# Feed-forward up-projection: one more Strassen–Winograd channel pair, activation sums taken from raw transposes, precomputed down-weight sums moved elsewhere

A Trainium2 kernel in Tile, reviewed for correctness before it was run.

## The reference

~~~python
import math
import jax, jax.numpy as jnp
from jax import lax
import numpy as np
D_MODEL = 1024
BATCH = 1
SEQ = 512
DEPTH = 2
HEAD_DIM = 64
A_GROUPS = ((128, 1), (512, 4), (2048, 16))
A_HEADS_PER_GROUP = 4
A_HEADS = A_HEADS_PER_GROUP * len(A_GROUPS)
A_WIDTH = A_HEADS * HEAD_DIM
B_HEADS = D_MODEL // HEAD_DIM
B_WIDTH = B_HEADS * HEAD_DIM
N_A = DEPTH // 2
N_B = DEPTH - N_A
D_FF = 2816
CONV_W = 3
ROPE_DIM = HEAD_DIM // 4
ROPE_THETA = 500000.0
BLK = 128
EPS = 1e-6
NEG = -1e30
kernel_name = "yoco_dilated_fox_convffn_trunk"
def rms_norm(x, g):
    x32 = x.astype(jnp.float32)
    y = x32 * lax.rsqrt(jnp.mean(x32 * x32, axis=-1, keepdims=True) + EPS)
    return (y * g.astype(jnp.float32)).astype(x.dtype)
def rope_tables(T):
    pos = jnp.arange(T, dtype=jnp.float32)
    inv = ROPE_THETA ** (-jnp.arange(0, ROPE_DIM, 2, dtype=jnp.float32) / ROPE_DIM)
    ang = pos[:, None] * inv[None, :]
    return jnp.cos(ang), jnp.sin(ang)
def apply_rope(t, cos, sin):
    half = ROPE_DIM // 2
    c = cos[None, :, None, :].astype(t.dtype)
    s = sin[None, :, None, :].astype(t.dtype)
    x1 = t[..., :half]
    x2 = t[..., half:ROPE_DIM]
    return jnp.concatenate([x1 * c - x2 * s, x2 * c + x1 * s, t[..., ROPE_DIM:]], axis=-1)
def banded_attention(q, k, v, n_back):
    N, L, H, D = q.shape
    nb = L // BLK
    qb = q.reshape(N, nb, BLK, H, D)
    kb = k.reshape(N, nb, BLK, H, D)
    vb = v.reshape(N, nb, BLK, H, D)
    def with_prev(t):
        prev = jnp.pad(t[:, :-1], ((0, 0), (1, 0), (0, 0), (0, 0), (0, 0)))
        return jnp.concatenate([prev, t], axis=2)
    kc, vc = with_prev(kb), with_prev(vb)
    s = jnp.einsum('nbqhd,nbkhd->nbhqk', qb, kc).astype(jnp.float32) * (D ** -0.5)
    rel = (jnp.arange(BLK)[:, None] + BLK) - jnp.arange(2 * BLK)[None, :]
    band = (rel >= 0) & (rel <= n_back)
    has_prev = (jnp.arange(nb)[:, None, None] > 0) | (jnp.arange(2 * BLK)[None, None, :] >= BLK)
    mask = band[None] & has_prev
    s = jnp.where(mask[None, :, None], s, NEG)
    m = jnp.max(s, axis=-1, keepdims=True)
    p = jnp.exp(s - m)
    l = jnp.sum(p, axis=-1, keepdims=True)
    o = jnp.einsum('nbhqk,nbkhd->nbqhd', (p / l).astype(v.dtype), vc)
    lse = (m + jnp.log(l))[..., 0]
    return o.reshape(N, L, H, D), lse.transpose(0, 1, 3, 2).reshape(N, L, H)
def dilated_mixer(xn, w_qkv, w_o, cos, sin):
    B, T, _ = xn.shape
    qkv = xn @ w_qkv
    q, k, v = jnp.split(qkv, 3, axis=-1)
    q = apply_rope(q.reshape(B, T, A_HEADS, HEAD_DIM), cos, sin)
    k = apply_rope(k.reshape(B, T, A_HEADS, HEAD_DIM), cos, sin)
    v = v.reshape(B, T, A_HEADS, HEAD_DIM)
    G = A_HEADS_PER_GROUP
    outs, lses = [], []
    for g, (window, r) in enumerate(A_GROUPS):
        L = T // r
        Lp = -(-L // BLK) * BLK
        def gather(t):
            t = t[:, :, g * G:(g + 1) * G].reshape(B, L, r, G, HEAD_DIM)
            t = t.transpose(0, 2, 1, 3, 4).reshape(B * r, L, G, HEAD_DIM)
            return jnp.pad(t, ((0, 0), (0, Lp - L), (0, 0), (0, 0)))
        o, lse = banded_attention(gather(q), gather(k), gather(v), window // r)
        o = o[:, :L].reshape(B, r, L, G, HEAD_DIM).transpose(0, 2, 1, 3, 4).reshape(B, T, G, HEAD_DIM)
        lse = lse[:, :L].reshape(B, r, L, G).transpose(0, 2, 1, 3).reshape(B, T, G)
        outs.append(o)
        lses.append(lse)
    alpha = jax.nn.softmax(jnp.stack(lses, axis=0), axis=0)
    o = jnp.concatenate([outs[g] * alpha[g][..., None].astype(outs[g].dtype)
                         for g in range(len(A_GROUPS))], axis=2)
    return o.reshape(B, T, A_WIDTH) @ w_o
def fox_mixer(xn, w_q, w_o, k, v, c):
    B, T, _ = xn.shape
    q = (xn @ w_q).reshape(B, T, B_HEADS, HEAD_DIM)
    c_t = c.transpose(0, 2, 1)
    scale = HEAD_DIM ** -0.5
    outs = []
    for i in range(T // BLK):
        q0, q1 = i * BLK, (i + 1) * BLK
        s = jnp.einsum('bqhd,bkhd->bhqk', q[:, q0:q1], k[:, :q1]).astype(jnp.float32) * scale
        s = s + (c_t[:, :, q0:q1, None] - c_t[:, :, None, :q1])
        causal = jnp.arange(q0, q1)[:, None] >= jnp.arange(q1)[None, :]
        s = jnp.where(causal, s, NEG)
        p = jax.nn.softmax(s, axis=-1).astype(v.dtype)
        outs.append(jnp.einsum('bhqk,bkhd->bqhd', p, v[:, :q1]))
    o = jnp.concatenate(outs, axis=1)
    return o.reshape(B, T, B_WIDTH) @ w_o
def conv_ffn(xn, w_up, cw, cb, w_down):
    a = xn @ w_up
    T = a.shape[1]
    ap = jnp.pad(a, ((0, 0), (CONV_W - 1, 0), (0, 0)))
    a = sum(ap[:, j:j + T] * cw[j] for j in range(CONV_W)) + cb
    gate, val = jnp.split(a, 2, axis=-1)
    return (jax.nn.gelu(gate, approximate=True) * val) @ w_down
def setup_inputs(seed: int = 0) -> dict:
    key = jax.random.key(seed)
    ks = jax.random.split(key, 14)
    def nrm(k, shape, fan_in):
        return jax.random.normal(k, shape, jnp.float32) * fan_in ** -0.5
    return {
        "x": jax.random.normal(ks[0], (BATCH, SEQ, D_MODEL), jnp.float32),
        "norm_gains": 1.0 + 0.05 * jax.random.normal(ks[1], (DEPTH, 4, D_MODEL), jnp.float32),
        "w_qkv_a": nrm(ks[2], (N_A, D_MODEL, 3 * A_WIDTH), D_MODEL),
        "w_o_a": nrm(ks[3], (N_A, A_WIDTH, D_MODEL), A_WIDTH),
        "w_q_b": nrm(ks[4], (N_B, D_MODEL, B_WIDTH), D_MODEL),
        "w_o_b": nrm(ks[5], (N_B, B_WIDTH, D_MODEL), B_WIDTH),
        "kv_norm": 1.0 + 0.05 * jax.random.normal(ks[6], (D_MODEL,), jnp.float32),
        "w_kvf": nrm(ks[7], (D_MODEL, 2 * B_WIDTH + B_HEADS), D_MODEL),
        "b_f": 3.0 + 0.5 * jax.random.normal(ks[8], (B_HEADS,), jnp.float32),
        "w_up": nrm(ks[9], (DEPTH, D_MODEL, 2 * D_FF), D_MODEL),
        "conv_w": nrm(ks[10], (DEPTH, CONV_W, 2 * D_FF), CONV_W),
        "conv_b": 0.01 * jax.random.normal(ks[11], (DEPTH, 2 * D_FF), jnp.float32),
        "w_down": nrm(ks[12], (DEPTH, D_FF, D_MODEL), D_FF),
    }
def reference(x, norm_gains, w_qkv_a, w_o_a, w_q_b, w_o_b, kv_norm, w_kvf, b_f,
              w_up, conv_w, conv_b, w_down):
    B, T, _ = x.shape
    cos, sin = rope_tables(T)
    h = x
    k_sh = v_sh = c_sh = None
    for l in range(DEPTH):
        g = norm_gains[l]
        if l < N_A:
            mix = dilated_mixer(rms_norm(h, g[0]), w_qkv_a[l], w_o_a[l], cos, sin)
        else:
            if l == N_A:
                kvf = rms_norm(h, kv_norm) @ w_kvf
                k_sh = kvf[..., :B_WIDTH].reshape(B, T, B_HEADS, HEAD_DIM)
                v_sh = kvf[..., B_WIDTH:2 * B_WIDTH].reshape(B, T, B_HEADS, HEAD_DIM)
                log_f = jax.nn.log_sigmoid((kvf[..., 2 * B_WIDTH:] + b_f).astype(jnp.float32))
                c_sh = jnp.cumsum(log_f, axis=1)
            j = l - N_A
            mix = fox_mixer(rms_norm(h, g[0]), w_q_b[j], w_o_b[j], k_sh, v_sh, c_sh)
        h = h + rms_norm(mix, g[1])
        f = conv_ffn(rms_norm(h, g[2]), w_up[l], conv_w[l], conv_b[l], w_down[l])
        h = h + rms_norm(f, g[3])
    return h
_drawn_inputs = setup_inputs
def setup_inputs(seed=0):
    import zlib
    import numpy as np
    out = dict(_drawn_inputs(seed))
    spreads = {}
    factors = {'conv_b': 4.734}
    for name, (base, spread) in spreads.items():
        noise = np.random.default_rng([zlib.crc32(name.encode()), seed]).standard_normal(out[name].shape)
        drawn = base * np.exp(spread * noise) if base else spread * noise
        out[name] = __import__('jax').numpy.asarray(drawn.astype(out[name].dtype))
    for name, factor in factors.items():
        out[name] = (out[name] * factor).astype(out[name].dtype)
    return out
~~~

## The kernel before

This version passed the check below.

Parts that the change does not touch are left out, as marked.

~~~python
from contextlib import ExitStack
from itertools import chain
import concourse.bass as bass
import concourse.tile as tile
from concourse import mybir
from concourse.masks import make_identity
from concourse._compat import with_exitstack
F32 = mybir.dt.float32
F32R = mybir.dt.float32r
BF16 = mybir.dt.bfloat16
AF = mybir.ActivationFunctionType
ALU = mybir.AluOpType
D = 1024
T = 512
NB = 4
KD = D // 128
HD = 64
DFF = 2816
NF = DFF // 128
EPS = 1e-6
NEG = -1e30
BIG = 3.0e38
PAIRS = range(2, 10)
ND = NF // 2
LAST = 3
class Weights:
    def __init__(self, nc, new_raw, new_pair, pieces):
        self.nc, self.new_raw, self.new_pair, self.pieces = nc, new_raw, new_pair, pieces
        self.ahead, self.ahead_dma = 4, 2
        self.scales, self.keep = {}, {}
        self.raw, self.ready, self.half_done = {}, {}, []
        self.n_dma = self.n_split = self.n_get = 0
    def load(self, n):
        while self.n_dma < min(n, len(self.pieces)):
            raw = self.new_raw(self.n_dma)
            for dst, src in self.pieces[self.n_dma](raw):
                self.nc.sync.dma_start(dst, src)
            self.raw[self.n_dma] = raw
            self.n_dma += 1
    def high(self, minus=False, copy=None):
        if self.n_split < len(self.pieces):
            self.load(self.n_split + 1 + self.ahead_dma)
# ... lines 43 to 55 left out
    def minus(self):
        raw, pair = self.half_done[-1]
        self.nc.scalar.activation(pair[:, 1], raw, AF.Copy, scale=-1.0)
    def low(self, eng=None):
        if self.half_done:
            raw, pair = self.half_done.pop()
# ... lines 62 to 76 left out
    def low_added(self):
        if self.half_done:
# ... lines 79 to 81 left out
            self.n_split += 1
    def high_added(self):
        self.high(True)
        self.low_added()
# ... lines 86 to 88 left out
    def split(self, n):
        while self.n_split < min(n, len(self.pieces)):
            self.high()
            self.low()
    def get(self):
        self.n_get += 1
        self.split(self.n_get + self.ahead - 1)
        return self.ready.pop(self.n_get - 1)
@with_exitstack
def trunk_kernel(ctx, tc, x, norm_gains, w_qkv_a, w_o_a, w_q_b, w_o_b, kv_norm, w_kvf, b_f,
# ... lines 99 to 101 left out
    cst = ctx.enter_context(tc.tile_pool(name="cst", bufs=1))
    p8 = ctx.enter_context(tc.tile_pool(name="p8", bufs=16))
    p4 = ctx.enter_context(tc.tile_pool(name="p4", bufs=10))
    p2 = ctx.enter_context(tc.tile_pool(name="p2", bufs=8))
    sml = ctx.enter_context(tc.tile_pool(name="sml", bufs=6))
    psp = ctx.enter_context(tc.tile_pool(name="psp", bufs=8, space=bass.MemoryType.PSUM))
    def t8(shape, dt=F32, name="t8"):
        return p8.tile(shape, dt, tag="t8", name=name)
    def t4(shape, dt=F32, name="t4"):
        return p4.tile(shape, dt, tag="t4", name=name)
    def t2(shape, dt=F32, name="t2"):
        return p2.tile(shape, dt, tag="t2", name=name)
    def bank(shape, name="bank"):
        return psp.tile(shape, F32, tag="ps", name=name)
    def small(n, name):
        return sml.tile([128, n], F32, tag=name, name=name)
# ... lines 118 to 180 left out
    W = Weights(nc, new_raw, lambda: t8([128, 2, 1024], F32R, name="w"), pieces)
    W.keep.update({first_values + i: None for i in range(4)})
    ctx.enter_context(tc.manual_schedule())
    h = cst.tile([128, NB, D], F32, name="h")
    def load_x(i, *blocks):
        s = slice(i * 512, (i + 1) * 512)
        for b in blocks:
            sp.dma_start(h[:, b, s], xv[b * 128:(b + 1) * 128, s])
    def load_gain(src, name):
        t = t4([128, D], name=name)
        sp.dma_start(t, bass.AP(tensor=src.tensor, offset=src.offset, ap=[[0, 128], [1, D]]))
        return t
    eps_t = cst.tile([128, 1], F32, name="eps_t")
    dve.memset(eps_t, EPS)
    load_x(0, 0)
    g_row = sml.tile([8, 128], F32, tag="grow", name="g_row", bufs=1)
# ... lines 197 to 207 left out
    act.activation(sml.tile([128, 1], F32, tag="sd", name="warm"), eps_t, AF.Sqrt)
    ident = cst.tile([128, 128], F32, name="ident")
# ... lines 210 to 213 left out
    gcol0 = sml.tile([128, 8], F32, tag="gcol0", name="gcol0", bufs=1)
# ... lines 215 to 223 left out
    mask0 = cst.tile([128, 256], F32, name="mask0")
    mask2 = cst.tile([128, 128], F32, name="mask2")
# ... lines 226 to 230 left out
    same = cst.tile([128, 4], F32, name="same")
# ... lines 232 to 239 left out
    W.load(4)
    def mm3(o, ah, al, bh, bl, first, last, shared=False):
        pe.matmul(o, ah, bh, start=first, stop=False, skip_group_check=shared)
        pe.matmul(o, ah, bl, start=False, stop=False, skip_group_check=shared)
        pe.matmul(o, al, bh, start=False, stop=last, skip_group_check=shared)
    def rstd_h(b, between=None):
        ss = small(1, "s1")
        junk = t2([128, D], BF16, name="junk")
# ... lines 248 to 275 left out
    class Mix:
# ... lines 277 to 280 left out
        def part(self, b, n, o, s, last):
# ... lines 282 to 292 left out
            dve.tensor_tensor(m[:, s], o, self.gain[:, s], ALU.mult)
        def add(self, b, parts=(slice(0, D),), done=None):
            _, m, sd, _ = self.st.pop(b)
            r = small(1, "rs")
# ... lines 297 to 301 left out
    def new_xT(name):
        hi = [t8([128, 4, T], F32R, name=f"{name}h{i}") for i in range(2)]
        lo = [t8([128, 4, T], F32R, name=f"{name}l{i}") for i in range(2)]
        return hi, lo
    def transpose_in(b, xn, xT, between=None):
        pts = []
        for i in range(2):
            pt = bank([128, 4, 128], name="xt_ps")
            for k in range(4):
                pe.transpose(pt[:, k, :], xn[:, (4 * i + k) * 128:(4 * i + k + 1) * 128], ident)
            pts.append(pt)
        s = slice(b * 128, b * 128 + 128)
        for i, pt in enumerate(pts):
            if i and between is not None:
                between()
            hi, lo = xT[0][i], xT[1][i]
            act.copy(hi[:, :, s], pt)
            dve.tensor_tensor(lo[:, :, s], pt, hi[:, :, s].bitcast(F32), ALU.subtract)
    def xs(xT, kc, s):
        return xT[0][kc // 4][:, kc % 4, s], xT[1][kc // 4][:, kc % 4, s]
    def feat_mm(w, xT, o, s):
        wh, wl = (t.rearrange("p (k c) -> p k c", k=8) for t in w)
        for kc in range(KD):
            bh, bl = xs(xT, kc, s)
            mm3(o[:, s], wh[:, kc, :], wl[:, kc, :], bh, bl, kc == 0, kc == KD - 1)
    ALL, LO, HI = slice(0, 512), slice(0, 256), slice(256, 512)
    class Proj:
        def __init__(self, KC, R, get_act):
            self.KC, self.R, self.get_act = KC, R, get_act
            self.w, self.banks, self.done = {}, {}, set()
        def weight(self, kc):
            while len(self.w) <= kc:
                self.w[len(self.w)] = W.get()
            return self.w[kc]
        def step(self, kc, b, hf):
            ah, al = self.get_act(kc)
            w = self.weight(kc)
            s = slice(b * 128, b * 128 + 128)
            if kc == 0:
                self.banks[b, hf] = bank([128, 512], name="acc")
            mm3(self.banks[b, hf], ah[:, s], al[:, s], w[0][:, H2[hf]], w[1][:, H2[hf]], kc == 0, kc == self.KC - 1)
        def both(self, kc, b):
            if (kc, b) not in self.done:
                self.done.add((kc, b))
                for hf in range(2):
                    self.step(kc, b, hf)
        def finish(self, bd, ahead, hook=None, after={}):
            n = self.KC - self.R
            if hook is None:
                for kc in range(n):
                    for b in range(NB):
                        self.both(kc, b)
                    self.w[kc] = None
            else:
                self.weight(n - 1)
                for b in range(NB):
                    if b == 2:
                        hook()
                    for kc in range(n):
                        self.both(kc, b)
            for b in range(NB):
                for hf in range(2):
                    for i in range(self.R):
                        if b == 0 and hf == 0:
                            W.ahead = ahead + self.R - i
                        self.step(n + i, b, hf)
                    bd.half(b, hf, hf, self.banks[b, hf])
                    if (b, hf) in after:
                        after[b, hf]()
            W.ahead = 4
    class Boundary:
        order = (0, 1, 2, 3)
        narrow = False
        def __init__(self, gain_mix, gain_next, name):
            self.mix, self.gain_next, self.name = Mix(gain_mix), gain_next, name
            self.xn, self.r = {}, {}
            self.xT = None
        def half(self, i, n, hf, o):
            b = self.order[i]
            self.mix.half(b, n, hf, o)
            if n == 0:
                if i >= 2:
                    self.transpose(self.order[i - 2])
                if i >= 1:
                    self.norm(self.order[i - 1])
            elif i == 3:
                self.mix.add(b, H2)
            else:
                self.mix.add(b)
        def norm(self, b):
            self.r[b] = (rstd_halves if b == self.order[3] else rstd_h)(b)
            self.xn[b] = normed(b, self.r[b], by_half(self.gain_next))
        def transpose(self, b):
            if self.xT is None:
                self.xT = new_xT(self.name)
            transpose_in(b, self.xn.pop(b), self.xT)
    class SharedBoundary(Boundary):
        order = (2, 3, 0, 1)
        def __init__(self, gain_mix, gains, name):
            super().__init__(gain_mix, None, name)
            self.gains = gains
        def half(self, i, n, hf, o):
            b = self.order[i]
            self.mix.half(b, n, hf, o)
            if (i, n) == (3, 0):
                self.transpose(self.order[1], lambda: self.norm(self.order[2]))
            elif n == 0 and i >= 1:
                self.norm(self.order[i - 1])
            if n == 1:
# ... lines 411 to 413 left out
        def norm(self, b):
            self.r[b] = rstd_h(b)
            self.xn[b] = xn = t4([128, D], name="xn")
            dve.tensor_scalar(xn, h[:, b, :], self.r[b], None, ALU.mult)
        def transpose(self, b, later=None):
            if self.xT is None:
                self.xT = new_xT(self.name)
# ... lines 421 to 454 left out
        def sum_high(self, name):
            o, hi, _ = self.split_of(name)
            act.copy(hi, o)
        def sum_low(self, name, added=False):
            o, hi, lo = self.split_of(name)
            if added:
# ... lines 461 to 475 left out
    class Final:
# ... lines 477 to 486 left out
        def part(self, b, n, o, c0):
# ... lines 488 to 490 left out
            if n == 2:
                self.out(b, (slice(0, 256), slice(256, 640), slice(640, D)))
    def first_products(bd, n):
        bd.norm(3)
        outs = [bank([128, T], name="first") for _ in range(n)]
        ws = []
        for i, o in enumerate(outs):
            if i == 1:
                W.ahead -= 1
            ws.append(W.get())
            feat_mm(ws[i], bd.xT, o, LO)
            if i < 2:
                bd.transpose(2 + i)
            if i == 1:
                W.ahead = 2
        for w, o in zip(ws, outs):
            feat_mm(w, bd.xT, o, HI)
        return outs
    def load_conv(l):
        rows = t2([44, 4, 128], name="cv_rows")
        for j in range(3):
            sp.dma_start(rows[:, j, :], conv_w[l, j].rearrange("(c p) -> c p", p=128))
        sp.dma_start(rows[:, 3, :], conv_b[l].rearrange("(c p) -> c p", p=128))
        return rows
    def conv_columns(rows):
# ... lines 516 to 518 left out
        cp = sml.tile([128, 4, 44], F32, tag="conv", name="conv", bufs=1)
        dve.tensor_copy(cp, pc)
        return cp
    def down_sums(pairs, place, queue, lag, behind, steps=False):
        live, n = [], len(pairs)
        def store(i):
            l, j = pairs[i]
            for q, t in enumerate(live[i]):
                queue.dma_start(dT[l][j, :, q * 1024:q * 1024 + 1024], t)
        for i in range(n + lag + behind):
            if i < n:
# ... lines 530 to 535 left out
                sp.dma_start(b[:, 512:1024], r[1, :, 0:512])
            single = steps and i - lag == n - 1
            if single:
                store(i - lag - behind)
            if 0 <= i - lag < n:
                a, b = live[i - lag]
                a0, a1, b0, b1 = a[:, 0:512], a[:, 512:1024], b[:, 0:512], b[:, 512:1024]
                for o, p, m in ((a0, a1, a0), (a1, b0, a1), (b0, b0, a0), (b1, b1, b0)):
                    dve.tensor_tensor(o, p, m, ALU.subtract)
                    if single and o is not b1:
                        yield
            if i >= lag + behind and not single:
                store(i - lag - behind)
            yield
    def down_each(pairs, eng):
        stores = []
        def store():
            for dst, src in stores:
                pool.dma_start(dst, src)
            stores.clear()
        for l, j in pairs:
            store()
            a, b = in_one()
            r = w_down[l][j * 256:j * 256 + 256, :].rearrange("(c p) d -> c p d", p=128)
            sp.dma_start(a, r[0])
            sp.dma_start(b[:, 0:512], r[1, :, 512:1024])
            sp.dma_start(b[:, 512:1024], r[1, :, 0:512])
            yield
            a0, a1, b0, b1 = a[:, 0:512], a[:, 512:1024], b[:, 0:512], b[:, 512:1024]
            for o, p, m in ((a0, a1, a0), (a1, b0, a1), (b0, b0, a0), (b1, b1, b0)):
                store()
                eng.tensor_tensor(o, p, m, ALU.subtract)
                if o is a1:
                    stores.append((dT[l][j, :, 0:1024], a))
                if o is b1:
                    stores.append((dT[l][j, :, 1024:2048], b))
                yield
        store()
        yield
    def in_one():
        t = t8([128, 2, 1024], name="dsums")
        return t[:, 0], t[:, 1]
    def in_two():
        return [t4([128, 1024], name="dsums") for _ in range(2)]
    def ffn(l, bd, cp, nxt, ahead, late):
        hD = tc.dram_tile([NF, 128, T], F32, name="hD")
        sD = tc.dram_tile([ND, 128, 256], F32, name="sD")
        hc = {}
        def biased(c, banks):
            bb = t4([128, 2, T], name="bb")
            for s, ch in ((0, c), (1, NF + c)):
                act.activation(bb[:, s, :], banks[s], AF.Identity, bias=cp[:, 3, ch:ch + 1],
                               scale=cp[:, 2, ch:ch + 1])
            return bb
        def shifted(c, banks, bb, s):
            ps, ch = banks[s], s * NF + c
            for n in (1, 2):
                dve.scalar_tensor_tensor(bb[:, s, n:], ps[:, :T - n], cp[:, 2 - n, ch:ch + 1], bb[:, s, n:],
                                         ALU.mult, ALU.add)
        def taps(c, banks, between=None):
            bb = t4([128, 2, T], name="bb")
            for s, ch in ((0, c), (1, NF + c)):
                act.activation(bb[:, s, :], banks[s], AF.Identity, bias=cp[:, 3, ch:ch + 1],
# ... lines 599 to 603 left out
        gated = []
        def product():
            if gated:
                c, bb = gated.pop()
                if c - 1 in hc:
                    pool.dma_start(hD[c - 1], hc.pop(c - 1))
                hc[c] = t2([128, T], name="hc")
                pool.tensor_tensor(hc[c], bb[:, 0, :], bb[:, 1, :], ALU.mult)
        def glu(c, bb):
            act.activation(bb[:, 0, :], bb[:, 0, :], AF.Gelu_apprx_tanh)
            gated.append((c, bb))
        def post(c, banks, between=None):
            product()
            glu(c, taps(c, banks, between))
        xT = None
        XA, XB = [], []
        def sums_in():
            v = [t8([128, 4, T], name=f"xsum{i}") for i in range(2)]
            for i in range(2):
                dve.tensor_tensor(v[i], xT[0][i].bitcast(F32), xT[1][i].bitcast(F32), ALU.add)
            yield
            dve.tensor_tensor(v[0][:, :, LO], v[0][:, :, HI], v[0][:, :, LO], ALU.subtract)
            dve.tensor_tensor(v[0][:, :, HI], v[1][:, :, HI], v[0][:, :, HI], ALU.subtract)
            yield
            dve.tensor_tensor(v[1][:, :, HI], v[1][:, :, HI], v[0][:, :, LO], ALU.subtract)
            dve.tensor_tensor(v[1][:, :, LO], v[1][:, :, LO], v[1][:, :, HI], ALU.subtract)
            yield
            lows = []
            def high(X, src, k):
                if not X:
                    X += [t8([128, 4, T], F32R, name="xsh"), t8([128, 4, T], F32R, name="xsl")]
                s = slice(k, k + 2)
                act.copy(X[0][:, s], src[:, s])
                lows.append((X[1][:, s], src[:, s], X[0][:, s].bitcast(F32)))
            def low():
                o, a, b = lows.pop(0)
                dve.tensor_tensor(o, a, b, ALU.subtract)
            high(XA, v[0], 0)
            low()
            yield
            high(XA, v[0], 2)
            low()
            yield
            high(XB, v[1], 0)
            high(XB, v[1], 2)
            yield
            low()
            low()
            yield
        W2 = {}
        def grab(more):
            W.load(W.n_split + 1)
            raw = W.raw.pop(W.n_split)
            W.n_split += 1
            W.load(W.n_split + more)
            return raw
        def prepare(p):
            first = p == PAIRS[0]
            def high(a, raw):
                w[a] = t8([128, 2, 1024], F32R, name="w")
                act.copy(w[a][:, 0], raw)
                W2[p, a] = w[a].rearrange("p s (k c) -> p s k c", k=4)
            def low(a, raw, engine=dve):
                engine.tensor_tensor(w[a][:, 1], raw, w[a][:, 0].bitcast(F32), ALU.subtract)
            def added(a, raw):
                act.activation(w[a][:, 1], raw, AF.Copy, scale=-1.0)
                pool.dma_start(w[a][:, 1], raw, accum_op=ALU.add)
# ... lines 671 to 676 left out
            if not first:
                low("A11", ga)
            yield
            va = grab(1)
            s3 = t4([128, 1024], name="wsum")
            dve.tensor_tensor(s3, ga, va, ALU.subtract)
            high("S3", s3)
            yield
            vb = grab(1)
            dve.tensor_tensor(va, va, vb, ALU.add)
            yield
            s2 = t4([128, 1024], name="wsum") if first else ga
            dve.tensor_tensor(s2, va, ga, ALU.subtract)
            high("S2", s2)
            gb = grab(1)
            high("A12", gb)
            yield
            low("S2", s2)
            low("A12", gb, dve if first else pool)
            high("S1", va)
            added("S1", va)
            W.load(W.n_split + 2)
            yield
            low("S3", s3)
            pool.tensor_tensor(gb, gb, s2, ALU.subtract)
            high("A22", vb)
            added("A22", vb)
            W.load(W.n_split + 3)
            yield
            high("S4", gb)
            added("S4", gb)
            yield
        def prepare_last():
            for added in (False, True, False, False):
                W.high(added)
                (W.low_added if added else W.low)()
                yield
            pair_sums(0)
            yield
            pair_highs(0)
            pair_sums(1)
# ... lines 718 to 721 left out
        H = slice(0, 512), slice(512, 1024)
# ... lines 723 to 766 left out
        db = {}
        def product_of(o, a, q, w, c, bp, first=False):
            s = slice(q * 256 + bp * 128, q * 256 + bp * 128 + 128)
            mm3(o, a[0][:, s], a[1][:, s], w[0][:, c], w[1][:, c], first, False, True)
# ... lines 771 to 777 left out
        def combine_one(bp):
# ... lines 779 to 785 left out
            dve.tensor_tensor(d, d, u3, ALU.add)
        def p_11(j, bp, part=slice(0, 512)):
            product_of(db[bp, 0][:, part], two[j][0], 1, two[j][1], part, bp)
        def p_21(j, bp):
# ... lines 790 to 792 left out
        def p_1(j, bp):
            p_11(j, bp)
            p_12(j, bp)
        def run(steps):
            for _ in steps:
                pass
        def down(nxt, ahead):
# ... lines 800 to 828 left out
            for j in range(2, ND - 2):
                for bp in range(2):
                    p_21(j, bp)
                if 2 <= j - 2 < ND - LAST - 2:
                    p_1(j - 2, 0)
                    p_1(j - 2, 1)
                    two.pop(j - 2)
                pair_two(j + 3)
            W.n_get += 3 * ND
            for i, b in enumerate(nxt.order):
                if ahead and i < 3:
                    W.split(W.n_split + 1)
                if b >= 2:
                    nxt.half(i, 0, 1, db[b, 1])
                    for j in range(ND - 2, ND):
                        p_21(j, b - 2)
                    nxt.half(i, 1, 0, db[b, 0])
                    for bp in range(2):
                        p_1(last[0] - 2 + i, bp)
                    if ahead and i == 1:
                        W.split(W.n_split + 1)
                    continue
                narrow = nxt.narrow and i == NB - 1
                for j in last:
                    p_11(j, b, slice(0, 256) if narrow else slice(0, 512))
                if narrow:
                    nxt.part(b, 0, db[b, 0][:, 0:256], 0)
                else:
                    nxt.half(i, 0, 0, db[b, 0])
                for j in last:
                    p_12(j, b)
                if not narrow:
                    nxt.half(i, 1, 1, db[b, 1])
                    continue
                nxt.part(b, 1, db[b, 1], 512)
                for j in last:
                    p_11(j, b, slice(256, 512))
                nxt.part(b, 2, db[b, 0][:, 256:512], 256)
        def half_mm(o, w, x, s, start):
            for k in range(4):
                mm3(o, w[:, 0, k, :], w[:, 1, k, :], x[0][:, k, s], x[1][:, k, s], start and k == 0, k == 3, True)
        def up(w, o, kcs):
            wh, wl = (t.rearrange("p (k c) -> p k c", k=8) for t in w)
            for kc in kcs:
                bh, bl = xs(xT, kc, ALL)
                mm3(o, wh[:, kc, :], wl[:, kc, :], bh, bl, kc == 0, kc == KD - 1)
        base = W.n_get
        first = first_products(bd, 3)
        xT = bd.xT
        first.append(bank([128, T], name="first"))
        up(W.get(), first[3], range(KD))
        extra = sums_in()
        next(extra)
        for _ in range(2):
            W.high_added()
        post(0, first[0:2])
        next(extra)
        W.high_added()
        post(1, first[2:4])
        W.ahead = 1
        steps = prepare(PAIRS[0])
        later_sums = down_each(late, dve)
        before = None
        for c in (2, 3):
            banks = [bank([128, T], name="up") for _ in range(2)]
            for s in range(2):
                up(W.get(), banks[s], range(KD))
                if (c, s) == (2, 1):
                    next(extra)
                    next(steps)
                    next(steps)
                    next(extra)
                    continue
                if s == 0 and before:
                    product()
                    bb = taps(*before)
                    next(steps)
                    glu(before[0], bb)
                else:
                    next(steps)
                for _ in range(3):
                    next(extra, None)
                if (c, s) != (3, 1):
                    next(steps)
                if c == 3 and s == 0:
                    next(later_sums, None)
            before = c, banks
        x11, x21, x22 = [(xT[0][i], xT[1][i], s) for i, s in ((0, LO), (1, LO), (1, HI))]
        factors = dict(A11=x11, S2=(*XB, HI), S3=(*XA, HI), A12=x21, S1=(*XA, LO), A22=(*XB, LO), S4=x22)
        def times(p, a, outs, start=False):
            w = W2.pop((p, a))
            x = factors[a]
            for q, o in enumerate(outs):
                half_mm(o, w[:, :, :, q * 128:q * 128 + 128], x[0:2], x[2], start)
        def begin(p):
            banks = [[bank([128, T], name="up") for _ in range(2)] for _ in range(2)]
            times(p, "A11", [b[0][:, LO] for b in banks], True)
            return banks
        def keep_first(banks):
            s1 = t2([128, 2, 256], name="csum")
            for q, b in enumerate(banks):
                act.copy(s1[:, q], b[0][:, LO])
            return s1
        def ends(pend):
            for c, banks, q, s1, s12 in pend:
                if s1 is not None:
                    o2, o3 = banks[0][:, HI], banks[1][:, LO]
                    dve.tensor_tensor(o3, o3, s12[:, q], ALU.add)
                    dve.tensor_tensor(o2, o2, s1[:, q], ALU.add)
        pend = [(*before, 0, None, None)]
        banks = begin(PAIRS[0])
        s1 = keep_first(banks)
        for p in PAIRS:
            nxt_steps = prepare(p + 1) if p + 1 in PAIRS else prepare_last()
            if p + 1 not in PAIRS:
                pair_load(0)
            o2, o3, o4 = [[b[i][:, h] for b in banks] for i, h in ((0, HI), (1, LO), (1, HI))]
            s17, s12 = (t2([128, 2, 256], name="csum") for _ in range(2))
            def sums(dst, os, src):
                for q in range(2):
                    dve.tensor_tensor(dst[q] if isinstance(dst, list) else dst[:, q], os[q], src[:, q], ALU.add)
            times(p, "S2", o2)
            if p == PAIRS[0]:
                for _ in range(5):
                    next(later_sums, None)
            ends(pend)
            ready, steps = steps, nxt_steps
            next(steps)
            bbs = [biased(*pend[0][:2])]
            if p + 1 in PAIRS:
                next(steps)
            next(ready)
            times(p, "S3", o3, True)
            sums(s12, o2, s1)
            bbs += [biased(*e[:2]) for e in pend[1:]]
            product()
            next(steps)
            shifted(*pend[0][:2], bbs[0], 0)
            times(p, "A12", [b[0][:, LO] for b in banks])
            sums(s17, o3, s1)
            next(steps)
            shifted(*pend[0][:2], bbs[0], 1)
            glu(pend[0][0], bbs[0])
# ... lines 972 to 1027 left out
    st0 = sml.tile([128, 4, 8], F32, tag="st0", name="st0", bufs=1)
    st = sml.tile([128, 3, 4, 8], F32, tag="st", name="st", bufs=1)
    xT = new_xT("xa")
    xP = new_xT("xp")
    rt = sml.tile([128, 2, 4], F32, tag="rt", name="rt", bufs=1)
# ... lines 1033 to 1079 left out
    P = {}
# ... lines 1081 to 1141 left out
    def factors():
        m, l = st[:, :, :, 0:4], st[:, :, :, 4:8]
        mn = sml.tile([128, 4, 4], F32, tag="f_mn", name="f_mn", bufs=1)
        f = sml.tile([128, 3, 4, 4], F32, tag="f_f", name="f_f", bufs=1)
        w = sml.tile([128, 3, 4, 4], F32, tag="f_w", name="f_w", bufs=1)
# ... lines 1147 to 1184 left out
    OT = {}
# ... lines 1186 to 1191 left out
    def combine(g, pr):
# ... lines 1193 to 1200 left out
        dve.tensor_tensor(lo, t, hi.bitcast(F32), ALU.subtract)
    def v_proj0(between):
        banks = []
        ws = [[t.rearrange("p (k c) -> p k c", k=4) for t in W.get()] for _ in range(2)]
        for b in range(4):
# ... lines 1206 to 1214 left out
            if b % 2:
                for i in range(2):
                    act.activation(V[0][:, b - 1 + i, :], banks[b // 2][:, i], AF.Identity, scale=factor(0, b - 1 + i))
                for f in between[b // 2]:
                    f()
    def later(f, *a):
        return lambda: f(*a)
    L = later
    W.ahead = 1
    ws, qk_banks = {}, {}
    def transposed0(b, i, k0=0, n=4):
# ... lines 1226 to 1228 left out
        return pt
    def high0(b, i, pt, k0=0):
        act.copy(xT[0][i][:, k0:k0 + pt.shape[1], b * 128:b * 128 + 128], pt)
    def low0(b, i, pt, k0=0):
        ks, s = slice(k0, k0 + pt.shape[1]), slice(b * 128, b * 128 + 128)
        dve.tensor_tensor(xT[1][i][:, ks, s], pt, xT[0][i][:, ks, s].bitcast(F32), ALU.subtract)
# ... lines 1235 to 1325 left out
    next(sums)
    def wide_proj(g, name, post, between, sums=range(4)):
        banks = [bank([128, T], name=name) for _ in range(4)]
        for s in range(4):
# ... lines 1330 to 1389 left out
    gcol = sml.tile([128, 16], F32, tag="gcol", name="gcol", bufs=1)
    cp = []
    def late():
        cp.append(conv_columns(rows))
        pg = bank([128, 16], name="g_ps")
        pe.transpose(pg, grow, ident[:16, :16])
        dve.tensor_copy(gcol, pg)
    bd = Boundary(load_gain(norm_gains[0, 1], "gain01"), load_gain(norm_gains[0, 2], "gain02"), "xb")
    down2 = down_each([(1, 0)], pool)
    more = L(next, down2, None)
    more()
    Proj(6, 4, lambda kc: (OT[kc // 2][:, 0, kc % 2, :], OT[kc // 2][:, 1, kc % 2, :])).finish(
        bd, 4, late, {(b, hf): more for b in range(NB) for hf in range(2)})
    more()
    more()
    wf = t2([128, 8, 16], name="wf")
    sp.dma_start(wf, w_kvf[:, 2048:2064].rearrange("(k p) c -> p k c", p=128))
    wfp = sml.tile([128, 8, 48], F32R, tag="wfp", name="wfp", bufs=1)
    dve.memset(wfp[:, :, 16:32].bitcast(F32), 0.0)
    dve.tensor_copy(wfp[:, :, 0:16], wf)
    dve.tensor_tensor(wfp[:, :, 32:48], wf, wfp[:, :, 0:16].bitcast(F32), ALU.subtract)
    bfc = sml.tile([16, 1], F32, tag="bfc", name="bfc", bufs=1)
    sp.dma_start(bfc, b_f.rearrange("(p o) -> p o", o=1))
    bd2 = SharedBoundary(load_gain(norm_gains[0, 3], "gain03"), gcol, "xk")
    ffn(0, bd, cp[0], bd2, 4, [(1, 1)])
    kst = {}
    def keep_keys(c, o):
        if c % 2 == 0:
            kst[c // 2] = t8([128, 2, 2, T], F32R, name=f"kst{c // 2}")
        k = kst[c // 2][:, c % 2]
        act.copy(k[:, 0], o)
        dve.tensor_tensor(k[:, 1], o, k[:, 0].bitcast(F32), ALU.subtract)
    def keys(c):
        o = bank([128, T], name="k_ps")
        feat_mm(W.get(), bd2.xT, o, ALL)
        keep_keys(c, o)
    c8 = t2([16, T], name="c8")
    def gates():
        fo = bank([48, T], name="f_ps")
        for kc in range(KD):
            for part in range(2):
                pe.matmul(fo, wfp[:, kc, :], xs(bd2.xT, kc, ALL)[part], start=kc + part == 0,
# ... lines 1432 to 1457 left out
    class Split:
        def __init__(self, raws):
            self.raws, self.w = list(raws), [t8([128, 2, 1024], F32R, name="w") for _ in raws]
            for w, raw in zip(self.w, raws):
                act.copy(w[:, 0], raw)
        def low(self, p, added=False):
            w, raw = self.w[p], self.raws[p]
            if added:
# ... lines 1466 to 1469 left out
            self.raws[p] = None
    def values(outs, x, tok, w, start=True):
        for p in range(2):
            wh, wl = [two_rows(w.w[p][:, i]) for i in range(2)]
# ... lines 1474 to 1765 left out
    N = len(units)
# ... lines 1767 to 1780 left out
    for n in range(N + 3):
# ... lines 1782 to 1812 left out
        if live and i == 1 and 2 <= j < 6:
            W.low(pool)
            if j == 5:
                W.high(copy=dve.tensor_copy)
                W.low()
        if n >= N + 3 - len(fill):
            po.both(*fill[n - N - 3 + len(fill)])
        if n >= N and n % 4 in (0, 2):
            values_of(n)
        while outs:
            f_out_high(outs.pop())
        if live and i == 0:
            q_high(j + 1)
        if live and (i == (j < 2) if j < 6 else (j, i) in ((6, 1), (7, 0))):
            W.high()
        if live and (j, i) in ((0, 1), (1, 1), (2, 1), (3, 1), (4, 1), (4, 3), (5, 2), (6, 1), (7, 0)):
            W.load(W.n_dma + 1)
    for _ in range(2):
        next(down1)
    f_out_low(7)
    W.ahead, W.ahead_dma = 4, 2
    cp = conv_columns(load_conv(1))
    bd = Boundary(load_gain(norm_gains[1, 1], "gain11"), load_gain(norm_gains[1, 2], "gain12"), "xc")
    po.finish(bd, 4)
    ffn(1, bd, cp, Final(load_gain(norm_gains[1, 3], "gain13")), 0, [(1, 4)])
_INS = ["x", "norm_gains", "w_qkv_a", "w_o_a", "w_q_b", "w_o_b", "kv_norm", "w_kvf", "b_f",
        "w_up", "conv_w", "conv_b", "w_down"]
_OUTS = [((1, 512, 1024), "float32")]
def _rope_table():
    import numpy as np
    inv = np.float32(500000.0) ** (-np.arange(0, 16, 2, dtype=np.float32) / np.float32(16))
    ang = np.arange(T, dtype=np.float32)[:, None] * inv.astype(np.float32)[None, :]
    c, s = np.cos(ang), np.sin(ang)
    t = np.concatenate([c, c, -s, s], axis=1).astype(np.float32)
# ... lines 1847 to 1849 left out
def kernel(**inputs):
# ... lines 1851 to 1858 left out
    for name, a in vals:
        arrays[f"in_{name}_dram"] = a
        args.append(nc.dram_tensor(f"in_{name}_dram", a.shape, _mybir.dt.from_np(a.dtype), kind="ExternalInput").ap())
    for i, (shape, dtype) in enumerate(_OUTS):
        dt = _mybir.dt.from_np(_np.dtype(dtype))
        args.append(nc.dram_tensor(f"out_{i}_dram", shape, dt, kind="ExternalOutput").ap())
# ... lines 1865 to 1869 left out
~~~

## The change

The change widens the seven-product scheme to channel pair 1, so that only channels 0, 1 and the last two of each feed-forward use plain up-projections. To have the activation sums early, the boundary copies each transposed block from PSUM into two full-precision tiles, and `sums_in` turns these into the four factors by token half. A new `first_pair` interleaves the first pair's products with its weight preparation, the taps of channel 1 and the start of the next pair. The down-weight sums (1,1) and (1,4), once computed inside this phase, move to the end of layer 0's down projection and to the layer-1 output projection.

~~~diff
--- before.py
+++ after.py
@@ -19,9 +19,9 @@
 NF = DFF // 128
 EPS = 1e-6
 NEG = -1e30
 BIG = 3.0e38
-PAIRS = range(2, 10)
+PAIRS = range(1, 10)
 ND = NF // 2
 LAST = 3
 class Weights:
     def __init__(self, nc, new_raw, new_pair, pieces):
@@ -316,8 +316,9 @@
                 between()
             hi, lo = xT[0][i], xT[1][i]
             act.copy(hi[:, :, s], pt)
             dve.tensor_tensor(lo[:, :, s], pt, hi[:, :, s].bitcast(F32), ALU.subtract)
+        return pts
     def xs(xT, kc, s):
         return xT[0][kc // 4][:, kc % 4, s], xT[1][kc // 4][:, kc % 4, s]
     def feat_mm(w, xT, o, s):
         wh, wl = (t.rearrange("p (k c) -> p k c", k=8) for t in w)
@@ -344,15 +345,17 @@
             if (kc, b) not in self.done:
                 self.done.add((kc, b))
                 for hf in range(2):
                     self.step(kc, b, hf)
-        def finish(self, bd, ahead, hook=None, after={}):
+        def finish(self, bd, ahead, hook=None, after={}, between=None):
             n = self.KC - self.R
             if hook is None:
                 for kc in range(n):
                     for b in range(NB):
                         self.both(kc, b)
                     self.w[kc] = None
+                if between is not None:
+                    between()
             else:
                 self.weight(n - 1)
                 for b in range(NB):
                     if b == 2:
@@ -383,8 +386,10 @@
                 if i >= 2:
                     self.transpose(self.order[i - 2])
                 if i >= 1:
                     self.norm(self.order[i - 1])
+                if i >= 2:
+                    self.keep_raw(2)
             elif i == 3:
                 self.mix.add(b, H2)
             else:
                 self.mix.add(b)
@@ -393,9 +398,14 @@
             self.xn[b] = normed(b, self.r[b], by_half(self.gain_next))
         def transpose(self, b):
             if self.xT is None:
                 self.xT = new_xT(self.name)
-            transpose_in(b, self.xn.pop(b), self.xT)
+                self.X, self.raw = [t8([128, 4, T], name=f"xsum{i}") for i in range(2)], []
+            pts = transpose_in(b, self.xn.pop(b), self.xT)
+            self.raw += [(x[:, :, b * 128:b * 128 + 128], pt) for x, pt in zip(self.X, pts)]
+        def keep_raw(self, n):
+            for _ in range(min(n, len(self.raw))):
+                act.copy(*self.raw.pop(0))
     class SharedBoundary(Boundary):
         order = (2, 3, 0, 1)
         def __init__(self, gain_mix, gains, name):
             super().__init__(gain_mix, None, name)
@@ -501,9 +511,10 @@
             feat_mm(ws[i], bd.xT, o, LO)
             if i < 2:
                 bd.transpose(2 + i)
             if i == 1:
-                W.ahead = 2
+                W.ahead = 1
+                bd.keep_raw(4)
         for w, o in zip(ws, outs):
             feat_mm(w, bd.xT, o, HI)
         return outs
     def load_conv(l):
@@ -546,13 +557,13 @@
                         yield
             if i >= lag + behind and not single:
                 store(i - lag - behind)
             yield
-    def down_each(pairs, eng):
+    def down_each(pairs, eng, queue=None):
         stores = []
         def store():
             for dst, src in stores:
-                pool.dma_start(dst, src)
+                (queue or pool).dma_start(dst, src)
             stores.clear()
         for l, j in pairs:
             store()
             a, b = in_one()
@@ -562,9 +573,10 @@
             sp.dma_start(b[:, 512:1024], r[1, :, 0:512])
             yield
             a0, a1, b0, b1 = a[:, 0:512], a[:, 512:1024], b[:, 0:512], b[:, 512:1024]
             for o, p, m in ((a0, a1, a0), (a1, b0, a1), (b0, b0, a0), (b1, b1, b0)):
-                store()
+                if queue is None:
+                    store()
                 eng.tensor_tensor(o, p, m, ALU.subtract)
                 if o is a1:
                     stores.append((dT[l][j, :, 0:1024], a))
                 if o is b1:
@@ -576,9 +588,9 @@
         t = t8([128, 2, 1024], name="dsums")
         return t[:, 0], t[:, 1]
     def in_two():
         return [t4([128, 1024], name="dsums") for _ in range(2)]
-    def ffn(l, bd, cp, nxt, ahead, late):
+    def ffn(l, bd, cp, nxt, ahead):
         hD = tc.dram_tile([NF, 128, T], F32, name="hD")
         sD = tc.dram_tile([ND, 128, 256], F32, name="sD")
         hc = {}
         def biased(c, banks):
@@ -617,39 +629,32 @@
             glu(c, taps(c, banks, between))
         xT = None
         XA, XB = [], []
         def sums_in():
-            v = [t8([128, 4, T], name=f"xsum{i}") for i in range(2)]
-            for i in range(2):
-                dve.tensor_tensor(v[i], xT[0][i].bitcast(F32), xT[1][i].bitcast(F32), ALU.add)
-            yield
+            v = bd.X
+            bd.X = None
+            XA.extend(t8([128, 4, T], F32R, name=n) for n in ("xsh", "xsl"))
+            XB.extend(t8([128, 4, T], F32R, name=n) for n in ("xsh", "xsl"))
+            def high(X, src, t):
+                act.copy(X[0][:, :, t], src[:, :, t])
+            def low(X, src, t):
+                dve.tensor_tensor(X[1][:, :, t], src[:, :, t], X[0][:, :, t].bitcast(F32), ALU.subtract)
             dve.tensor_tensor(v[0][:, :, LO], v[0][:, :, HI], v[0][:, :, LO], ALU.subtract)
             dve.tensor_tensor(v[0][:, :, HI], v[1][:, :, HI], v[0][:, :, HI], ALU.subtract)
+            dve.tensor_tensor(v[1][:, :, HI], v[1][:, :, HI], v[0][:, :, LO], ALU.subtract)
+            high(XB, v[1], HI)
             yield
-            dve.tensor_tensor(v[1][:, :, HI], v[1][:, :, HI], v[0][:, :, LO], ALU.subtract)
             dve.tensor_tensor(v[1][:, :, LO], v[1][:, :, LO], v[1][:, :, HI], ALU.subtract)
+            low(XB, v[1], HI)
+            high(XA, v[0], HI)
             yield
-            lows = []
-            def high(X, src, k):
-                if not X:
-                    X += [t8([128, 4, T], F32R, name="xsh"), t8([128, 4, T], F32R, name="xsl")]
-                s = slice(k, k + 2)
-                act.copy(X[0][:, s], src[:, s])
-                lows.append((X[1][:, s], src[:, s], X[0][:, s].bitcast(F32)))
-            def low():
-                o, a, b = lows.pop(0)
-                dve.tensor_tensor(o, a, b, ALU.subtract)
-            high(XA, v[0], 0)
-            low()
+            low(XA, v[0], HI)
             yield
-            high(XA, v[0], 2)
-            low()
+            high(XA, v[0], LO)
+            high(XB, v[1], LO)
+            low(XA, v[0], LO)
             yield
-            high(XB, v[1], 0)
-            high(XB, v[1], 2)
-            yield
-            low()
-            low()
+            low(XB, v[1], LO)
             yield
         W2 = {}
         def grab(more):
             W.load(W.n_split + 1)
@@ -691,14 +696,23 @@
             gb = grab(1)
             high("A12", gb)
             yield
             low("S2", s2)
-            low("A12", gb, dve if first else pool)
-            high("S1", va)
-            added("S1", va)
+            if first:
+                low("S3", s3)
+                low("A12", gb)
+                yield
+                high("S1", va)
+            else:
+                low("A12", gb, pool)
+                high("S1", va)
+                added("S1", va)
             W.load(W.n_split + 2)
             yield
-            low("S3", s3)
+            if first:
+                low("S1", va)
+            else:
+                low("S3", s3)
             pool.tensor_tensor(gb, gb, s2, ALU.subtract)
             high("A22", vb)
             added("A22", vb)
             W.load(W.n_split + 3)
@@ -834,13 +848,17 @@
                     p_1(j - 2, 1)
                     two.pop(j - 2)
                 pair_two(j + 3)
             W.n_get += 3 * ND
+            fill = down_each([(1, 1)], dve, pool) if ahead else iter(())
+            next(fill, None)
             for i, b in enumerate(nxt.order):
                 if ahead and i < 3:
                     W.split(W.n_split + 1)
                 if b >= 2:
                     nxt.half(i, 0, 1, db[b, 1])
+                    for _ in range(5):
+                        next(fill, None)
                     for j in range(ND - 2, ND):
                         p_21(j, b - 2)
                     nxt.half(i, 1, 0, db[b, 0])
                     for bp in range(2):
@@ -875,45 +893,23 @@
         base = W.n_get
         first = first_products(bd, 3)
         xT = bd.xT
         first.append(bank([128, T], name="first"))
+        W.ahead = 1
         up(W.get(), first[3], range(KD))
+        steps = prepare(PAIRS[0])
         extra = sums_in()
+        next(steps)
         next(extra)
         for _ in range(2):
-            W.high_added()
+            next(steps)
+        next(extra)
+        next(steps)
         post(0, first[0:2])
+        next(steps)
         next(extra)
-        W.high_added()
-        post(1, first[2:4])
-        W.ahead = 1
-        steps = prepare(PAIRS[0])
-        later_sums = down_each(late, dve)
-        before = None
-        for c in (2, 3):
-            banks = [bank([128, T], name="up") for _ in range(2)]
-            for s in range(2):
-                up(W.get(), banks[s], range(KD))
-                if (c, s) == (2, 1):
-                    next(extra)
-                    next(steps)
-                    next(steps)
-                    next(extra)
-                    continue
-                if s == 0 and before:
-                    product()
-                    bb = taps(*before)
-                    next(steps)
-                    glu(before[0], bb)
-                else:
-                    next(steps)
-                for _ in range(3):
-                    next(extra, None)
-                if (c, s) != (3, 1):
-                    next(steps)
-                if c == 3 and s == 0:
-                    next(later_sums, None)
-            before = c, banks
+        next(steps)
+        before = 1, first[2:4]
         x11, x21, x22 = [(xT[0][i], xT[1][i], s) for i, s in ((0, LO), (1, LO), (1, HI))]
         factors = dict(A11=x11, S2=(*XB, HI), S3=(*XA, HI), A12=x21, S1=(*XA, LO), A22=(*XB, LO), S4=x22)
         def times(p, a, outs, start=False):
             w = W2.pop((p, a))
@@ -934,24 +930,57 @@
                 if s1 is not None:
                     o2, o3 = banks[0][:, HI], banks[1][:, LO]
                     dve.tensor_tensor(o3, o3, s12[:, q], ALU.add)
                     dve.tensor_tensor(o2, o2, s1[:, q], ALU.add)
-        pend = [(*before, 0, None, None)]
-        banks = begin(PAIRS[0])
-        s1 = keep_first(banks)
-        for p in PAIRS:
+        def parts_of(banks):
+            return [[b[i][:, h] for b in banks] for i, h in ((0, HI), (1, LO), (1, HI))]
+        def sums(dst, os, src):
+            for q in range(2):
+                dve.tensor_tensor(dst[q] if isinstance(dst, list) else dst[:, q], os[q], src[:, q], ALU.add)
+        def first_pair(p, c, taps_of):
+            banks = begin(p)
+            own, nxt = steps, prepare(p + 1)
+            o2, o3, o4 = parts_of(banks)
+            s17, s12 = (t2([128, 2, 256], name="csum") for _ in range(2))
+            times(p, "S2", o2)
+            next(own)
+            next(extra)
+            s1 = keep_first(banks)
+            times(p, "S3", o3, True)
+            sums(s12, o2, s1)
+            next(extra)
+            next(own)
+            times(p, "A12", [b[0][:, LO] for b in banks])
+            sums(s17, o3, s1)
+            product()
+            bb = taps(c, taps_of)
+            next(own)
+            next(nxt)
+            next(nxt)
+            glu(c, bb)
+            times(p, "S1", o2)
+            product()
+            sums(o4, o2, s17)
+            next(nxt)
+            next(nxt)
+            later = begin(p + 1)
+            next(nxt)
+            s1_later = keep_first(later)
+            times(p, "A22", o3)
+            next(nxt)
+            times(p, "S4", o2)
+            pend = [(2 * p + q, banks[q], q, s1, s12) for q in range(2)]
+            out = pend, later, s1_later, nxt
+            next(nxt)
+            return out
+        pend, banks, s1, steps = first_pair(PAIRS[0], *before)
+        for p in PAIRS[1:]:
             nxt_steps = prepare(p + 1) if p + 1 in PAIRS else prepare_last()
             if p + 1 not in PAIRS:
                 pair_load(0)
-            o2, o3, o4 = [[b[i][:, h] for b in banks] for i, h in ((0, HI), (1, LO), (1, HI))]
+            o2, o3, o4 = parts_of(banks)
             s17, s12 = (t2([128, 2, 256], name="csum") for _ in range(2))
-            def sums(dst, os, src):
-                for q in range(2):
-                    dve.tensor_tensor(dst[q] if isinstance(dst, list) else dst[:, q], os[q], src[:, q], ALU.add)
             times(p, "S2", o2)
-            if p == PAIRS[0]:
-                for _ in range(5):
-                    next(later_sums, None)
             ends(pend)
             ready, steps = steps, nxt_steps
             next(steps)
             bbs = [biased(*pend[0][:2])]
@@ -1410,9 +1439,9 @@
     dve.tensor_tensor(wfp[:, :, 32:48], wf, wfp[:, :, 0:16].bitcast(F32), ALU.subtract)
     bfc = sml.tile([16, 1], F32, tag="bfc", name="bfc", bufs=1)
     sp.dma_start(bfc, b_f.rearrange("(p o) -> p o", o=1))
     bd2 = SharedBoundary(load_gain(norm_gains[0, 3], "gain03"), gcol, "xk")
-    ffn(0, bd, cp[0], bd2, 4, [(1, 1)])
+    ffn(0, bd, cp[0], bd2, 4)
     kst = {}
     def keep_keys(c, o):
         if c % 2 == 0:
             kst[c // 2] = t8([128, 2, 2, T], F32R, name=f"kst{c // 2}")
@@ -1829,13 +1858,15 @@
             W.load(W.n_dma + 1)
     for _ in range(2):
         next(down1)
     f_out_low(7)
+    down3 = down_each([(1, 4)], dve, sp)
+    next(down3)
     W.ahead, W.ahead_dma = 4, 2
     cp = conv_columns(load_conv(1))
     bd = Boundary(load_gain(norm_gains[1, 1], "gain11"), load_gain(norm_gains[1, 2], "gain12"), "xc")
-    po.finish(bd, 4)
-    ffn(1, bd, cp, Final(load_gain(norm_gains[1, 3], "gain13")), 0, [(1, 4)])
+    po.finish(bd, 4, None, {(0, 1): L(next, down3)}, L(lambda: [next(down3) for _ in range(4)]))
+    ffn(1, bd, cp, Final(load_gain(norm_gains[1, 3], "gain13")), 0)
 _INS = ["x", "norm_gains", "w_qkv_a", "w_o_a", "w_q_b", "w_o_b", "kv_norm", "w_kvf", "b_f",
         "w_up", "conv_w", "conv_b", "w_down"]
 _OUTS = [((1, 512, 1024), "float32")]
 def _rope_table():
~~~

## The check

The check is the build for the chip, then a run in the instruction-level simulator with its race detector on. The run must end, and the outputs must be finite and agree with the reference within bounds. The ways it can end:

A. it passes
B. a data race: two accesses to the same memory (SBUF, PSUM or DRAM) that nothing orders, a PSUM bank conflict among them
C. a semaphore race: a wait that different increments can meet, or an increment or clear that is not ordered with a wait and can change what the wait sees
D. deadlock or hang: instructions wait on each other for ever, whether the build finds the cycle, the simulator stops, or the run times out
E. NaN or inf turns up in an output or on the way
F. wrong values: finite, but they differ from the reference by more than the check allows
G. a read of memory that was never written or still holds another tile's data, or an access out of bounds
H. the build refuses the kernel: no space, an operand or instruction that the hardware rules do not allow, or a check of the builder such as low-precision accumulation
I. the chip stops the program with an error

## The review, before the run

**t8 slots (16), least trusted.** `self.X` adds two tiles at `half(2, 0)`, through `self.keep_raw(2)`.
- In layer 0, `Proj(6, 4, ...)` still holds `OT[1]`, `OT[2]`, four output weights, four weights split ahead and four `xT` tiles. With X that is 16.
- The `down2` tile makes 17. Five `more` calls have run by then, and its second store comes in the sixth, after `half(2, 0)`.
- So the copy into `X[1]` must wait for a release that is later in the code. That store is on the Pool queue, behind a Pool subtraction, and depends on no later ACT work. The output weights can also drain on PE: `xn[1]` is made before `keep_raw`, and banks remain for the next transposes.
- This is a stall, not a cycle.
- In layer 1, `down3` stores at `(0, 1)`. If the hidden R is 4, the count is exactly 16.

**t8 inside `ffn`.** `xT` 4, X 2, XA/XB 4 and the live W2 tiles peak at 14 before `begin(p)`. X dies with the fifth `next(extra)`. Safe.

**`fill` in `down`.** One more t8 tile is loaded on SP, and DVE then waits for it. PE goes on through `p_21` and `p_1` without DVE, so weight tiles are released and a slot appears.

**Generator counts.**
- `sums_in` has 5 yields: three `next(extra)` in `ffn`, two in `first_pair`.
- `prepare` for the first pair has one more yield than before. The old use was 7 + `next(ready)` = 8; the new is 6 + 3 = 9.
- `nxt` takes 7 steps, then `next(ready)` in the loop, as in the steady state.
- `down3`: 1 + 4 + 1 = 6 yields. `fill`: 1 + 5, then the default `None`.
- No StopIteration.

**Low parts before use.** S2, S3 and A12 are complete at the sixth step, before `times(p, "S2", o2)`. S1 and A22 come at the eighth and S4 at the ninth, each ahead of its product. XB HI and XA HI are complete after three `extra` steps; both LO halves after five, before S1 and A22.

**PSUM banks.** In `first_products`, two outputs and four transposes make 6, and `bd.keep_raw(4)` frees four before the third output. In `first_pair`, two banks for channel 1 plus four make 6. The taps free two, and `begin(p + 1)` first writes two more. The loop reaches 8 as before.

**Accumulation.** A11 opens the bank with start, so S2 on HI overwrites cleared bits. S3 opens the second bank. `keep_first` copies P1 before A12 adds to it; `s12` reads o2 before S1; `sums(o4, o2, s17)` follows S1. `ends(pend)` finishes C12 and C21. The algebra holds.

**Two readers of one transpose bank.** DVE forms `lo` from `pt` while ACT later copies `pt` to X. The Trainium skill's PSUM page counts even two reads by different engines as a collision. Tile orders accesses to the same bank of one tensor, so this is closed.

**Weight indices.** `n_split` is base+4 on entry. With `W.ahead = 1`, the third and fourth gets split nothing more, so `grab` starts at base+4. Then 4 + 36 + 4 = 44 pieces, as before (8 + 32 + 4). The hidden piece list must follow `PAIRS`; a hard-coded four channels would give wrong values.

**t4 and t2.** At the S2 step t4 holds a gain, four raws, s3, s2 and one `bb`: 8 of 10. t2 holds s1, s12, s17, two `hc` and the next s1: 6 of 8.

**DRAM sums.** `(1, 1)` and `(1, 4)` are both stored well before layer 1's down projection reads them. The four in-place subtractions keep their order.

**Numerics.** X holds the exact transpose rather than hi + lo. One more pair in the same scheme changes little.

Chances: A 61%, B 4%, C 1%, D 17%, E 1%, F 7%, G 4%, H 4%, I 1%.
Forecast: A.

## The result

The version passed the check. It also gave the right result on a Trainium2 chip.

## Why

The run shows that the build found no slot cycle, that the race detector found nothing, and that the values agree with the reference. The reasons below are read from the code; the slips are not run.

**Activation sums.** `transpose` queues two entries per block, so four blocks queue eight. `self.keep_raw(2)` runs inside `half(2, 0)` and `half(3, 0)` and drains four. `bd.keep_raw(4)` in `first_products` drains the other four, before `sums_in` takes `v = bd.X`. A count of 2 there would have left columns 384 to 511 of both tiles unwritten. `sums_in` would then have read bytes never written, which the simulator fills with NaN, or bytes of an earlier tile, a read that it refuses. `keep_raw` is called only after a transpose has created `self.raw`. `SharedBoundary` overrides `half`, so it never meets that call.

**PSUM banks.** Up to that drain, `first_products` uses two output banks and four transpose banks, six of eight. In `first_pair`, channel 1 holds two and the pair takes four. `bb = taps(c, taps_of)` reads the first two for the last time before `begin(p + 1)` first writes two more.

**Weight index.** Four pieces are split on entry, up to base+4. The gets ask for base+4, base+4, base+3 and base+4, because `W.ahead = 1` is in force for the last two. `grab` therefore begins at base+4. With the old value 2 at the fourth get, base+5 would have been asked for. The first raw piece of pair 1 would then have been split as a plain weight, and every later `grab` would have been one piece off.

**Generator steps.** `prepare` for the first pair is advanced six times in `ffn` and three times in `first_pair`. The printed lines show eight yields on that path, so nine calls without a default need one more, in the lines left out ahead of the first printed yield. With it, step six ends with `low("S2", s2)`, `low("S3", s3)` and `low("A12", gb)`, before the S2 product. Step eight completes S1 and starts A22, and step nine makes S4, all ahead of their products. `sums_in` has five yields and five calls: three, then two. `down3` has six yields and gets 1 + 4 + 1 calls. One call more would have raised StopIteration, since these calls have no default. `fill` uses `next(fill, None)`, so its surplus calls are harmless.

**Accumulation.** A11 opens the first bank of each channel with start, so S2 without start overwrites the other columns, whose bits are clear. S3 opens the second bank. `s1 = keep_first(banks)` stands before the A12 product adds into the same columns. `sums(s12, o2, s1)` stands before S1 adds into `o2`, and `sums(o4, o2, s17)` before S4 does. Moving `keep_first`, and with it `sums(s12, o2, s1)`, behind A12 would have put two products into `s1` and spoilt three of the four quarters. No matmul adds onto `o4`, which only DVE writes.

**t8 slots.** In layer 0 the count may reach 17 against 16. In code order the waiter, the ACT copy into the second X tile, stands in `half(2, 0)`. The possible holder, the `down2` tile, is last read by a store that the following `more` call issues on the Pool queue. That store needs the Pool subtractions and the loads before them, and no ACT work that stands after the waiting copy, so by the code shown a full pool gives a wait and no cycle.

What stays open is the true peak of that pool, because part of what holds its slots is in lines left out. The same holds for the layer-1 projection, and for the piece list: the correct result says that it matches nine pairs, but not how.

## On a chip

ACT and DVE both read each transpose bank before the change too, but there DVE needed the `hi` that ACT had just written. The new ACT copy into X has no such data dependence on DVE's read, and the Trainium skill's PSUM page says that even two reads by different engines in one bank and quadrant collide. Here the chip run came out right, which fits the ordering that Tile gives accesses to one bank; it does not show the result under other timings, and nothing shown measures those.

## The review in hindsight

The forecast was right. The steps that decided it were the counts: "The old use was 7 + `next(ready)` = 8; the new is 6 + 3 = 9", the five yields of `sums_in` matched with three and two calls, and the weight index that stays at base+4. The suspicion about t8 slots was tested by placing the waiting ACT copy and the later Pool store in code order and asking whether the store needs ACT.

## What to carry to other kernels

When work is interleaved by stepping generators by hand, count the yields against every `next`, and write beside each step which operand it completes and which product needs it. When a queue of delayed copies holds PSUM banks, check that pushes equal drains before the first reader of the result. When a plain consumer and a raw consumer share one look-ahead index, compute the index at the hand-over. When a slot count exceeds the pool, follow the holder's last access back through data, engine order and other slot waits, and check whether it leads to an access that is itself waiting for a slot.
